# A change to a kernel

A Trainium2 kernel in Tile. Each change is traced through the code before it is run; then its result is given, and at the end why.

## The inputs

From the reference program:

~~~python
D_MODEL = 1024
BATCH = 1
SEQ = 2048
DEPTH = 1
GRID_W = 64
CTX_LEN = 256
N_HEADS_A = 8
HEAD_DIM_A = 128
WIDTH_A = N_HEADS_A * HEAD_DIM_A
QKV_CONV = 3
CHUNK = 64
WIDTH_B = 1024
N_GROUPS_B = 8
CONV_B = 3
N_DIR = 2
SPLIT_SIZES = (3 * WIDTH_A, WIDTH_A, 2 * N_DIR * N_HEADS_A, WIDTH_B, WIDTH_B, WIDTH_B, WIDTH_B, D_MODEL, D_MODEL)
IN_COLS = sum(SPLIT_SIZES)
DN_ALPHA = (2.0 * DEPTH) ** 0.25
DN_BETA = (8.0 * DEPTH) ** -0.25
LN_EPS = 1e-5
RMS_EPS = 1e-6
L2_EPS = 1e-6
kernel_name = "hybrid_gdn_shortconv_dit_block"
_first_inputs = setup_inputs
_drawn_inputs = setup_inputs
def setup_inputs(seed: int = 0) -> dict:
    key = jax.random.key(seed)
    ks = jax.random.split(key, 20)
    f32 = jnp.float32
    nrm = lambda k, shape, s: jax.random.normal(k, shape, f32) * s
    dt = jnp.exp(jax.random.uniform(ks[9], (DEPTH, N_DIR, N_HEADS_A), f32, np.log(1e-3), np.log(1e-1)))
    return {
        "x": nrm(ks[0], (BATCH, SEQ, D_MODEL), 1.0),
        "c": nrm(ks[1], (BATCH, D_MODEL), 1.0),
        "ctx": nrm(ks[2], (BATCH, CTX_LEN, D_MODEL), 1.0),
        "c_ctx": nrm(ks[3], (D_MODEL,), 1.0),
        "w_mod": nrm(ks[4], (DEPTH, D_MODEL, 3 * D_MODEL), 0.5 * D_MODEL ** -0.5),
        "b_mod": nrm(ks[5], (DEPTH, 3 * D_MODEL), 0.01),
        "w_in": nrm(ks[6], (DEPTH, D_MODEL, IN_COLS), D_MODEL ** -0.5),
        "b_in": nrm(ks[7], (DEPTH, IN_COLS), 0.01),
        "conv_qkv_w": nrm(ks[8], (DEPTH, QKV_CONV, 3 * WIDTH_A), QKV_CONV ** -0.5),
        "a_log": jnp.log(jax.random.uniform(ks[10], (DEPTH, N_DIR, N_HEADS_A), f32, 1.0, 16.0)),
        "dt_bias": dt + jnp.log(-jnp.expm1(-dt)),
        "o_norm_w": 1.0 + nrm(ks[11], (DEPTH, HEAD_DIM_A), 0.01),
        "conv_b_w": nrm(ks[12], (DEPTH, CONV_B, WIDTH_B), CONV_B ** -0.5),
        "conv_b_b": nrm(ks[13], (DEPTH, WIDTH_B), 0.01),
        "w_a": nrm(ks[14], (DEPTH, WIDTH_A, D_MODEL), DN_BETA * WIDTH_A ** -0.5),
        "w_b": nrm(ks[15], (DEPTH, WIDTH_B, D_MODEL), DN_BETA * WIDTH_B ** -0.5),
        "w_out": nrm(ks[16], (DEPTH, D_MODEL, D_MODEL), DN_BETA * D_MODEL ** -0.5),
        "ln_g": 1.0 + nrm(ks[17], (DEPTH, D_MODEL), 0.01),
        "ln_b": nrm(ks[18], (DEPTH, D_MODEL), 0.01),
    }
def setup_inputs(seed=0):
    import zlib
    import numpy as np
    out = dict(_first_inputs(seed))
    spreads = {}
    factors = {'ctx': 8.0,
     'c_ctx': 8.0,
     'b_mod': 8.0,
     'b_in': 8.0,
     'a_log': 8.0,
     'dt_bias': 5.424,
     'o_norm_w': 8.0,
     'conv_b_b': 8.0,
     'ln_g': 5.75,
     'ln_b': 5.802}
    for name, (base, spread) in spreads.items():
        noise = np.random.default_rng([zlib.crc32(name.encode()), seed]).standard_normal(out[name].shape)
        drawn = base * np.exp(spread * noise) if base else spread * noise
        out[name] = __import__('jax').numpy.asarray(drawn.astype(out[name].dtype))
    for name, factor in factors.items():
        out[name] = (out[name] * factor).astype(out[name].dtype)
    return out
def setup_inputs(seed=0):
    import zlib
    import numpy as np
    out = dict(_drawn_inputs(seed))
    spreads = {}
    factors = {'o_norm_w': 200.0,
     'conv_b_b': 200.0,
     'ln_g': 170.495,
     'ln_b': 180.538,
     'conv_b_w': 14.899,
     'w_b': 3.656}
    for name, (base, spread) in spreads.items():
        noise = np.random.default_rng([zlib.crc32(name.encode()), seed]).standard_normal(out[name].shape)
        drawn = base * np.exp(spread * noise) if base else spread * noise
        out[name] = __import__('jax').numpy.asarray(drawn.astype(out[name].dtype))
    for name, factor in factors.items():
        out[name] = (out[name] * factor).astype(out[name].dtype)
    return out
~~~

## The kernel

This version passes the check below. Parts that the changes do not touch are left out, as marked.

~~~python
from contextlib import ExitStack, contextmanager
import concourse.bass as bass
import concourse.tile as tile
from concourse import mybir
from concourse.masks import make_identity
F32 = mybir.dt.float32
FR = mybir.dt.float32r
AF = mybir.ActivationFunctionType
ALU = mybir.AluOpType
PSUM = bass.MemoryType.PSUM
DRAM = bass.MemoryType.DRAM
AXX = mybir.AxisListType.X
P = 128
D = 1024
KT = 8
H = 8
NX = 16
NCH = 18
L2_EPS = 1e-6
RMS_EPS = 1e-6
LN_EPS = 1e-5
DN_ALPHA = 2.0 ** 0.25
NEG = -1.0e30
FILL = lambda i: {-3: 24, -2: 84, -1: 56}[i] if i < 0 else 24 if i < 16 else 24 if i < 25 else 27
JOBS = [("b", t) for t in (1, 2, 0, 3)] + [("a", g) for g in range(4)]
ORDER, LATE = "1675243", "43"
GROUPS = [[6, 7, 8, 9], [4, 5, 10, 11], [2, 3, 12, 13], [0, 1, 14, 15]]
def bc(ap, n):
    return ap.to_broadcast([ap.shape[0], ap.shape[1], n])
class Kern:
    def __init__(self, tc):
        self.tc = tc
        self.nc = tc.nc
        self.es = ExitStack()
        self.due, self.tick, self.phase_of, self.pending, self.tail, self.yx = [], 0, {}, [], False, None
    def consts(self, pool, tmp):
        nc = self.nc
        ident = pool.tile([P, P], F32, name="ident")
        make_identity(nc, ident)
        self.ident = ident
        def blk(name, pat, sl, n, scale=None, **kw):
            t = pool.tile([P, n], F32, name=name)
            nc.vector.reduce_sum(t, sl(ident.rearrange(pat, **kw)), axis=mybir.AxisListType.XY if n == 1 else AXX)
            return t
        one = lambda name, b, lo, hi: blk(name, "p (a b) -> p a b", lambda v: v[:, :, lo:hi], 1, b=b)
# ... lines 46 to 65 stand in the diff
            mk = pool.tile([P, P], F32, name=f"mask{d}")
            nc.gpsimd.memset(mk, 0.0)
            nc.gpsimd.affine_select(out=mk, in_=mk, compare_op=ALU.is_ge, fill=NEG, base=0,
                                    pattern=[[st, P]], channel_multiplier=cm)
            self.mask.append(mk)
    def gdn_pools(self, es):
        tc = self.tc
        self.gb = self.pool(es, "gb", 2)
        self.g2 = es.enter_context(tc.tile_pool(name="g2", bufs=2, reuse_waits="tile"))
        self.g1 = es.enter_context(tc.tile_pool(name="g1", bufs=1, reuse_waits="tile"))
        self.pg = es.enter_context(tc.tile_pool(name="pg", bufs=2, space=PSUM, reuse_waits="tile"))
# ... lines 77 to 82 stand in the diff
        v["kT"] = self.gk.tile([P, H, P], F32, name="kT", bufs=3)
        nc.sync.dma_start(v["kT"], src["kT"])
        v["gcb"] = self.gb.tile([P, H, P], F32, name="gcb")
        nc.sync.dma_start(v["gcb"].rearrange("p h t -> p (h t)"), src["gc"])
    def visit_load_q(self, v):
        if v["latent"]:
            v["qT"] = self.g1.tile([P, H, P], F32, name="qT")
            self.nc.sync.dma_start(v["qT"], v["src"]["qT"])
    def visit_load2(self, v):
        nc, g2, d, ci = self.nc, self.g2, v["d"], v["n"]
        src = v["src"]
        v["kt"] = kt = g2.tile([P, H, P], F32, name="kt")
        nc.sync.dma_start(kt, src["k"])
        v["vh"] = g2.tile([P, H, P], F32, name="vh")
        nc.sync.dma_start(v["vh"], src["v"])
        nc.gpsimd.tensor_tensor(out=kt, in0=kt, in1=bc(v["kd8"].unsqueeze(2), P), op=ALU.mult)
    def visit_decay(self, v):
        nc, g2, d, ci = self.nc, self.g2, v["d"], v["n"]
        gcT = self.gc[:, ci, d * 8:d * 8 + 8]
        cj = self.cc[:, ci, d * 8:d * 8 + 8]
        gcb = v["gcb"]
        gl = gcb[:, :, 127 if d == 0 else 0]
        t8 = g2.tile([P, 8], F32, name="t8", bufs=4)
        nc.vector.scalar_tensor_tensor(out=t8, in0=gcT, scalar=-1.0, in1=gl, op0=ALU.mult, op1=ALU.add)
        nc.vector.tensor_scalar(out=t8, in0=t8, scalar1=0.0, scalar2=None, op0=ALU.min)
        v["kd8"] = kd8 = g2.tile([P, 8], F32, name="kd8", bufs=4)
        nc.scalar.activation(out=kd8, in_=t8, func=AF.Exp)
        nc.vector.tensor_tensor(out=kd8, in0=kd8, in1=cj, op=ALU.mult)
        v["d8"] = d8 = g2.tile([P, 8], F32, name="d8", bufs=4)
        nc.scalar.activation(out=d8, in_=gl, func=AF.Exp)
        if v["latent"]:
            v["qd"] = qd = g2.tile([P, H, P], F32, name="qd", bufs=3)
            nc.scalar.activation(out=qd, in_=gcb, func=AF.Exp)
            nc.gpsimd.tensor_tensor(out=qd, in0=qd, in1=v["qT"], op=ALU.mult)
        for h in range(H):
            nc.vector.scalar_tensor_tensor(out=gcb[:, h, :], in0=gcb[:, h, :], scalar=gcT[:, h:h + 1], in1=self.mask[d],
                                           op0=ALU.subtract, op1=ALU.min)
        nc.scalar.activation(out=gcb, in_=gcb, func=AF.Exp)
        v["cj"] = cj
    def gram(self, v, name, rhs):
        nc = self.nc
        v[name] = N = self.g2.tile([P, H, P], F32, name=name, bufs=2 if name == "N" else 3)
        kT, keep = v["kT"], v["keep"][name]
        if v["again"]:
            nc.sync.dma_start(N, keep)
            nc.vector.tensor_tensor(out=N, in0=N, in1=v["gcb"], op=ALU.mult)
            return
        for g in range(2):
            hs = slice(4 * g, 4 * g + 4)
            kk = self.pg.tile([P, 4, P], F32, name="gram")
            for h in range(4 * g, 4 * g + 4):
                nc.tensor.matmul(kk[:, h - 4 * g, :], kT[:, h, :], rhs[:, h, :], start=True, stop=True)
            if v["latent"]:
                kc = self.g1.tile([P, 4, P], F32, name="zat", bufs=2)
                co = self.cc[:, v["n"], 8 - 8 * v["d"]:16 - 8 * v["d"]]
                nc.scalar.copy(out=kc, in_=kk)
                nc.gpsimd.tensor_tensor(out=kc, in0=kc, in1=bc(co[:, hs].unsqueeze(2), P), op=ALU.mult)
                nc.sync.dma_start(keep[:, hs], kc)
# ... lines 141 to 172 stand in the diff
    def inv_w16(self, v):
        nc = self.nc
        wp = self.pi.tile([P, H, 32], F32, name="pinv")
# ... lines 176 to 185 stand in the diff
        dp = self.pi.tile([P, H, 32], F32, name="pinv")
        for h in range(H):
            for g in range(4):
                s = slice(32 * g, 32 * g + 32)
                nc.tensor.matmul(dp[s, h, :], v["w16"][s, h, :], r32[s, h, :], start=True, stop=True)
        cs = slice(16, 32) if d == 0 else slice(0, 16)
        nc.vector.scalar_tensor_tensor(out=r32[:, :, cs], in0=dp[:, :, cs], scalar=self.m16[d], in1=r32[:, :, cs],
                                       op0=ALU.mult, op1=ALU.add)
        nc.vector.transpose(self.fl(r32t), self.fl(r32))
        v["r64"] = r64 = g2.tile([P, H, 64], F32, name="r64")
        v["r64t"] = r64t = g2.tile([P, H, 64], F32, name="r64t", bufs=1)
        for hf in range(2):
            c = slice(32 * hf, 32 * hf + 32)
            nc.scalar.mul(out=r64[:, :, c], in_=r32, mul=self.m32[hf])
            nc.scalar.mul(out=r64t[:, :, c], in_=r32t, mul=self.m32[hf])
    def blocks(self, d, b):
        lo, hi = (0, 1) if d == 0 else (1, 0)
        return [(slice(2 * b * g + b * lo, 2 * b * g + b * lo + b), slice(2 * b * g + b * hi, 2 * b * g + b * hi + b))
                for g in range(P // (2 * b))]
    def inv_w32(self, v):
        nc = self.nc
        wp = self.pi.tile([P, H, 32], F32, name="pinv")
        v["w32"] = w32 = self.g2.tile([P, H, 32], F32, name="w32i", bufs=1)
        for p1, p2 in self.blocks(v["d"], 32):
            for h in range(H):
                nc.tensor.matmul(wp[p2, h, :], v["N"][p1, h, p2], v["r32t"][p1, h, :], start=True, stop=True)
        for _, p2 in self.blocks(v["d"], 32):
            with self.tc.high_priority(100):
                nc.scalar.copy(out=w32[p2], in_=wp[p2])
    def inv_d32(self, v):
        nc, d, r32, w32 = self.nc, v["d"], v["r32"], v["w32"]
        lo, hi = (0, 1) if d == 0 else (1, 0)
        dp = self.pi.tile([P, H, 32], F32, name="pinv")
        c1, c2 = slice(32 * lo, 32 * lo + 32), slice(32 * hi, 32 * hi + 32)
        blks = self.blocks(d, 32)
        for p1, p2 in blks:
            for h in range(H):
                nc.tensor.matmul(dp[p1, h, :], w32[p2, h, :], r32[p2, h, :], start=True, stop=True)
        for p1, _ in blks:
            nc.scalar.mul(out=v["r64"][p1, :, c2], in_=dp[p1], mul=-1.0)
        p1, p2 = blks[lo]
        dt = self.pi.tile([P, H, 32], F32, name="pinv")
        for h in range(H):
            nc.tensor.matmul(dt[p2, h, :], r32[p2, h, :], w32[p2, h, :], start=True, stop=True)
        nc.scalar.mul(out=v["r64t"][p2, :, c1], in_=dt[p2], mul=-1.0)
        v["R"] = R = self.g2.tile([P, H, P], F32, name="R")
        for hf in range(2):
            c = slice(64 * hf, 64 * hf + 64)
            nc.scalar.mul(out=R[:, :, c], in_=v["r64"], mul=self.m64[hf])
    def inv_w64(self, v):
        nc = self.nc
        (p1, p2), = self.blocks(v["d"], 64)
        wp = self.pi.tile([P, H, 64], F32, name="pinv")
        for h in range(H):
            nc.tensor.matmul(wp[p2, h, :], v["N"][p1, h, p2], v["r64t"][p1, h, :], start=True, stop=True)
        v["w64"] = self.g2.tile([P, H, 64], F32, name="w64", bufs=1)
        with self.tc.high_priority(100):
            nc.scalar.copy(out=v["w64"][p2], in_=wp[p2])
    def inv_d64(self, v):
# ... lines 245 to 249 left out
        nc.scalar.mul(out=v["R"][p1, :, p2], in_=dp[p1], mul=-1.0)
    def st_ks(self, v):
        if v["first"]:
# ... lines 253 to 262 left out
    def st_v(self, v, g):
        nc = self.nc
        ps = self.pst.tile([P, 4, P], F32, name="pst")
        for h in range(4 * g, 4 * g + 4):
            nc.tensor.matmul(ps[:, h - 4 * g, :], v["R"][:, h, :], v["vh"][:, h, :], start=True, stop=True)
        v["v2", g] = v2 = self.g2.tile([P, 4, P], F32, name="v2")
        with self.tc.high_priority(100):
            nc.scalar.copy(out=v2, in_=ps)
    def st_o(self, v, g):
        nc, S, v2 = self.nc, self.S[v["d"]], v["v2", g]
        if v["latent"]:
            po = self.pst.tile([P, 4, P], F32, name="pst")
            for h in range(4 * g, 4 * g + 4):
                j = h - 4 * g
                nc.tensor.matmul(po[:, j, :], v["qd"][:, h, :], S[:, h, :], start=True, stop=False)
                nc.tensor.matmul(po[:, j, :], v["QK"][:, h, :], v2[:, j, :], start=False, stop=True)
            v["o_cb"][0](g, po)
    def st_u(self, v, g):
        nc, S, v2 = self.nc, self.S[v["d"]], v["v2", g]
        pu = self.pst.tile([P, 4, P], F32, name="pst")
        for h in range(4 * g, 4 * g + 4):
            nc.tensor.matmul(pu[:, h - 4 * g, :], v["kt"][:, h, :], v2[:, h - 4 * g, :], start=True, stop=True)
        if v["first"]:
            nc.scalar.copy(out=S[:, 4 * g:4 * g + 4, :], in_=pu)
# ... lines 287 to 290 left out
    def load_w(self, src, c0, n=P):
        nc = self.nc
        raw = self.wp.tile([P, KT, n], F32, name="wraw", bufs=2)
        nc.sync.dma_start(raw, src[:, c0:c0 + n].rearrange("(k p) n -> p k n", p=P))
        return self.split_w(raw, n)
    def split_w(self, raw, n=P):
        wh = self.wp.tile([P, KT, n], FR, name="wh")
        wl = self.wp.tile([P, KT, n], FR, name="wl")
        self.split(wh, wl, raw, self.tail and self.nc.vector)
        return wh, wl
    def split(self, hi, lo, src, eng=None):
        self.nc.scalar.copy(out=hi, in_=src)
        (eng or self.nc.gpsimd).tensor_tensor(out=lo, in0=src, in1=hi.bitcast(F32), op=ALU.subtract)
    def dense(self, ps, w, a, msl=slice(None), nsl=slice(None)):
# ... lines 305 to 308 left out
            mm(ps, wh[:, k, msl], al[:, k, nsl], start=False, stop=False)
            mm(ps, wl[:, k, msl], ah[:, k, nsl], start=False, stop=(k == KT - 1))
    def build(self, I, out):
        tc, nc, es = self.tc, self.nc, self.es
        self.I = I
        x2 = I["x"][0]
        self.w_in = I["w_in"][0]
        cp = es.enter_context(tc.tile_pool(name="cp", bufs=1))
        dr = es.enter_context(tc.tile_pool(name="dr", bufs=1, space=DRAM))
        dt = lambda n, s: dr.tile(s, F32, name=n)
        lens = [512, 512, 512, 512, 256]
        self.t_d = [dt(f"td{i}", [7, P, 512]) for i in range(4)]
        self.qT_d = [dt(f"qTd{i}", [4, P, H, P]) for i in range(4)]
        self.kT_d = [dt(f"kTd{i}", [n // P, P, H, P]) for i, n in enumerate(lens)]
        self.k_d = [dt(f"kd{i}", [n // P, P, H, P]) for i, n in enumerate(lens)]
        self.v_d = [dt(f"vd{i}", [n // P, P, H, P]) for i, n in enumerate(lens)]
        self.yb_d = [dt(f"ybd{i}", [H, P, 512]) for i in range(4)]
        self.za_d = [dt(f"zad{i}", [4, P, H, P]) for i in range(4)]
        self.ga_d = [dt(f"gad{i}", [H, P, 512]) for i in range(4)]
        self.gb_d = [dt(f"gbd{i}", [H, P, 512]) for i in range(4)]
        self.mb_d = [dt(f"mbd{i}", [H, P, 512]) for i in range(4)]
        self.mg_d = [dt(f"mgd{i}", [H, P, 512]) for i in range(4)]
        self.ya_d = [dt(f"yad{i}", [H, P, 512]) for i in range(4)]
        self.o_d = [dt(f"od{i}", [P, H, P]) for i in range(NX)]
# ... lines 333 to 338 stand in the diff
        self.ngam = cp.tile([P, NCH, 16], F32, name="ngam")
        self.ssk = cp.tile([P, NCH, H], F32, name="ssk")
        self.ssq = cp.tile([P, NCH, H], F32, name="ssq")
        self.sqk = cp.tile([P, NCH, H], F32, name="sqk")
        self.eps_l2 = cp.tile([P, 1], F32, name="epsl2")
        nc.vector.memset(self.eps_l2, L2_EPS)
        nc.vector.memset(self.ssk, 0.0)
        self.eps_ln = cp.tile([P, 1], F32, name="epsln")
        nc.vector.memset(self.eps_ln, LN_EPS)
        e1, eb, ef, e2, ew = (ExitStack() for _ in range(5))
        self.projections(e1, eb, cp)
        eb.close()
        self.wp = self.pool(ew, "wp", 2, side="right")
        def settle():
            e1.close()
            self.pf = self.pool(ef, "pf", 2, space=PSUM)
            self.gdn_pools(e2)
        self.ek = ExitStack()
        fil = self.window(ew, settle)
        self.ek.close()
        e2.close()
        with ExitStack() as e3:
            self.final(e3, ew, x2, out[0], fil)
        ef.close()
        es.close()
    def pool(self, es, name, bufs=1, **kw):
        return es.enter_context(self.tc.tile_pool(name=name, bufs=bufs, reuse_waits="tile", **kw))
    def projections(self, es, eb, cp):
        nc, I = self.nc, self.I
# ... lines 368 to 376 left out
        with ExitStack() as em:
            ctx, xs = self.modulation(cp, self.pool(em, "wm", side="right"))
# ... lines 379 to 386 left out
        self.wp = self.pool(e1, "wp", 2, side="right")
# ... lines 388 to 395 left out
        for k in range(KT):
            self.turn_in(xs[0], k, 0, self.hb[0][k])
        for k in range(4):
            for kk in (k, k + 4):
                self.turn_in(xs[1], kk, 0, self.hb[1][kk])
# ... lines 401 to 407 left out
        steps = self.strassen(units)
# ... lines 409 to 411 left out
        raw = self.wp.tile([P, KT, P], F32, name="wraw")[:, :, 0:32]
# ... lines 413 to 421 left out
    def tokens_of(self, t):
        x = self.I["x"][0][t * 512:t * 512 + 512].rearrange("(b p) d -> b p d", p=P)
        at = None if t else [self.hb[1][2 * b:2 * b + 2] for b in range(4)]
        return [y for b in (0, 2) for y in self.tokens(self.st, [x[b], x[b + 1]], not t, at and at[b:b + 2])]
    def units(self, pair):
# ... lines 427 to 440 left out
        def add(c0, evac, bias=None):
            out.append(dict(c0=c0, evac=evac, bias=bias))
        def root():
            c = slice(8, 16) if pair else slice(0, NCH)
            nc.scalar.activation(out=self.sqk[:, c], in_=self.ssk[:, c], func=AF.Sqrt, bias=self.eps_l2)
        for kind, base in (("k", 8), ("v", 16), ("q", 0)):
            for h in range(0, H, 2):
                def evac(i, j, src, kind=kind, ct=base + h, h=h):
                    self.qkv_out(src, ct + i, kind, h + i, tts(j), 512)
                add((base + h) * P, evac)
# ... lines 451 to 458 left out
        def branch(m):
            xs, t = {}, {}
            col = lambda seg, i: bT[:, bcol(seg, m) + i:bcol(seg, m) + i + 1]
            c11 = lambda: ph["ev"].tile([P, 512], F32, name="c11")
            def evac_x(i, j, src):
                xs[i, j] = src
                if (i, j) == (0, 0):
                    xs[0, 0] = c11()
                    nc.scalar.activation(out=xs[0, 0], in_=src, func=AF.Identity, bias=col(0, 0))
            def evac_c(i, j, src):
                cx = src
                if (i, j) == (0, 0):
                    cx = xs[0, 0]
                    nc.vector.scalar_tensor_tensor(out=cx, in0=src, scalar=col(2, 0), in1=cx, op0=ALU.add, op1=ALU.mult)
                else:
                    nc.vector.tensor_tensor(out=cx, in0=src, in1=xs[i, j], op=ALU.mult)
# ... lines 475 to 496 left out
        first = len(out)
        for m in range(0, 8, 2):
            branch(m)
        out[first]["before"] = phase("b", open_b)
# ... lines 501 to 505 left out
        first = len(out)
# ... lines 507 to 520 left out
        out[first]["before"] = phase("g", open_g)
        if pair == 0:
            es = ExitStack()
            for q in range(4):
                def late(q=q):
                    if q == 0:
                        self.sp = self.pool(es, "sp")
                    xs = self.tokens(self.sp, [self.I["x"][0][r + q * P:r + q * P + P, :] for r in (1024, 1536)])
                    for k in range(4):
                        self.later(5 + k, lambda k=k: self.turn_pair(xs, q, k))
                out[first + 1 + 2 * q]["after"] = late
# ... lines 532 to 539 left out
    def prep_b(self, k):
        nc, hb = self.nc, self.hb
        b11, b12, b22, b21 = hb[0][k], hb[1][k], hb[1][k + 4], hb[0][k + 4]
        sub = lambda o, a, b: nc.vector.tensor_tensor(out=o, in0=a, in1=b, op=ALU.subtract)
        put = lambda c, src, eng=None: self.split(*self.B[c, k], src, eng)
# ... lines 545 to 555 left out
    def turn_pair(self, xs, q, k):
        nc = self.nc
        tp = self.pt.tile([P, 4, P], F32, name="pt")
        for i, (x, kk) in enumerate(((xs[0], k), (xs[1], k), (xs[1], k + 4), (xs[0], k + 4))):
            nc.tensor.transpose(tp[:, i, :], self.part(x, kk * P, P), self.ident)
# ... lines 561 to 563 left out
        for o, a, b in ((4, 1, 0), (1, 2, 1), (5, 2, 4), (6, 5, 3)):
            nc.vector.tensor_tensor(out=t[:, o], in0=t[:, a], in1=t[:, b], op=ALU.subtract)
# ... lines 566 to 581 left out
    def gate_rows(self, pool):
        nc, mm = self.nc, self.nc.tensor.matmul
        src = lambda i: self.I["w_mod"][0][i % KT * P:i % KT * P + P, 2048 + i // KT * 512:2560 + i // KT * 512]
        ps = last = None
        for i in range(17):
# ... lines 587 to 590 left out
            if last:
# ... lines 592 to 596 left out
                if k == KT - 1:
                    row = pool.tile([2, 512], F32, name="gw", bufs=2)
                    nc.scalar.copy(out=row, in_=ps)
# ... lines 600 to 604 left out
    def strassen(self, units):
# ... lines 606 to 608 left out
        def load(u):
            u["raw"] = []
            for kh in range(2):
                raw = ap.tile([P, 4, 256], F32, name=f"raw{kh}", bufs=2)
                nc.sync.dma_start(raw, self.w_in[512 * kh:512 * kh + 512, u["c0"]:u["c0"] + 256].rearrange("(k p) n -> p k n", p=P))
                u["raw"].append(raw)
        def sums(u, pool=nc.gpsimd):
# ... lines 616 to 618 left out
            for eng, o, a, b, op in ((pool, s1, a21, a22, ALU.add), (nc.vector, s2, s1, a11, ALU.subtract),
                                     (pool, s3, a11, a21, ALU.subtract), (nc.vector, s4, a12, s2, ALU.subtract)):
# ... lines 621 to 628 left out
        def product(u, c, ps, first, last):
            hi, lo = u["A"][c]
            for k in range(4):
                bh, bl = B[c, k]
                mm(ps, hi[:, k, :], bh, start=(first and k == 0), stop=False, skip_group_check=not first)
                mm(ps, hi[:, k, :], bl, start=False, stop=False, skip_group_check=not first)
                mm(ps, lo[:, k, :], bh, start=False, stop=(last and k == 3), skip_group_check=not first)
        def unit(u, nxt):
# ... lines 637 to 646 left out
            def combine(c, ps):
                if c == "1":
                    t["u2"] = tile("u2")
                    nc.scalar.copy(out=t["u2"], in_=ps)
# ... lines 651 to 661 left out
                elif c == "4":
                    stt(out=t["u3"], in0=t["u3"], scalar=b1, in1=ps, op0=ALU.add, op1=ALU.subtract)
# ... lines 664 to 667 left out
            for j, c in enumerate(ORDER):
# ... lines 669 to 682 left out
                else:
                    self.pending.append(post)
# ... lines 685 to 705 left out
        self.pending.append(units[-1]["close"])
    def later(self, n, fn):
        self.due.append((self.tick + n, fn))
# ... lines 709 to 714 left out
    def modulation(self, cp, wmp):
        nc, I = self.nc, self.I
        pt, pd, dma = self.pt, self.pd, nc.sync.dma_start
        cr = wmp.tile([16, P], F32, name="cr")
        dma(cr[0:8], I["c"][0].rearrange("(k p) -> k p", p=P))
        dma(cr[8:16], I["c_ctx"].rearrange("(k p) -> k p", p=P))
# ... lines 721 to 723 left out
        load = lambda k: dma(wm[k], I["w_mod"][0][k * P:(k + 1) * P, 0:2048])
        for k in range(6):
            load(k)
        rows = wmp.tile([P, 3, P], F32, name="rows")
        b_in = I["b_in"][0]
        nc.scalar.dma_start(rows[0:32, 0], b_in[0:4096].rearrange("(t p) -> t p", p=P))
        nc.scalar.dma_start(rows[32:80, 0], b_in[4128:10272].rearrange("(t p) -> t p", p=P))
        nc.scalar.dma_start(rows[0:72, 1], I["conv_qkv_w"][0].rearrange("w (t p) -> (w t) p", p=P))
        nc.scalar.dma_start(rows[72:96, 1], I["conv_b_w"][0].rearrange("w (t p) -> (w t) p", p=P))
        nc.scalar.dma_start(rows[96:104, 1], I["conv_b_b"][0].rearrange("(t p) -> t p", p=P))
        nc.scalar.dma_start(rows[104:105, 1], I["o_norm_w"])
        nc.scalar.dma_start(rows[0:24, 2], I["b_mod"][0].rearrange("(t p) -> t p", p=P))
        self.bab = cp.tile([32, 1], F32, name="bab")
        nc.scalar.dma_start(self.bab, b_in[4096:4128].unsqueeze(1))
# ... lines 738 to 740 left out
        ident = self.ident
        cst = pt.tile([P, 16], F32, name="pt")
        nc.tensor.transpose(cst, cr, ident[:16, :16])
# ... lines 744 to 752 left out
        nc.vector.tensor_tensor(out=cr4[:, :, 2:4], in0=ck, in1=cr4[:, :, 0:2].bitcast(F32), op=ALU.subtract)
        pr = [pd.tile([4, 512], F32, name="pd") for _ in range(4)]
        mm = nc.tensor.matmul
        sl = [slice(m * 512, (m + 1) * 512) for m in range(4)]
        for k in range(KT):
# ... lines 758 to 761 left out
            for m in range(4):
                if k in parts:
                    mm(pr[m], cr4[:, k, :], wh[:, sl[m]], start=False, stop=False)
                    mm(pr[m][0:2], cr4[:, k, 0:2], wl[:, sl[m]], start=False, stop=False)
                else:
                    mm(pr[m], cs4[:, k, :], wm[k][:, sl[m]], start=(k == 0), stop=(k == KT - 1))
# ... lines 768 to 770 left out
        for i, (n, t) in enumerate(((24, bmT), (80, self.biasT), (105, self.cvT))):
            i = (i + 2) % 3
            tp = pt.tile([P, n], F32, name="pt")
            nc.tensor.transpose(tp, rows[0:n, i], ident[:n, :n])
# ... lines 775 to 778 left out
        for m in range(4):
            if m % 2:
                nc.vector.tensor_copy(out=mrow[:, sl[m]], in_=pr[m])
            else:
                nc.scalar.copy(out=mrow[:, sl[m]], in_=pr[m])
        pmod = pt.tile([P, 16, 4], F32, name="pt")
        for m in range(16):
            nc.tensor.transpose(pmod[:, m, :], mrow[:, m * P:(m + 1) * P], ident[:4, :4])
        self.mods = mods = cp.tile([P, 16, 2], F32, name="mods")
        nc.vector.reduce_sum(mods, pmod.rearrange("p m (a s) -> p m s a", s=2), axis=AXX)
        nc.vector.tensor_tensor(out=mods, in0=mods, in1=bmT[:, 0:16].unsqueeze(2).to_broadcast([P, 16, 2]), op=ALU.add)
# ... lines 790 to 805 left out
    def tokens(self, pool, srcs, act=False, xs=None):
        nc, n = self.nc, len(srcs)
        xs = xs or [[pool.tile([P, D], F32, name="xt", bufs=None if pool is self.st else 2)] for _ in srcs]
        mv = pool.tile([P, n, 2], F32, name="lnmv", bufs=2)
        for b in range(n):
            w = D // len(xs[b])
            for i, x in enumerate(xs[b]):
                nc.sync.dma_start(x, srcs[b][:, i * w:i * w + w])
            st = pool.tile([P, 2, 6], F32, name="lnst", bufs=2)
            for i in range(2):
                nc.vector.bn_stats(st[:, i, :], self.part(xs[b], 512 * i, 512))
# ... lines 817 to 819 left out
        rs = self.rsqrt(pool, var)
        if act:
            nc.vector.scalar_tensor_tensor(out=var, in0=mv[:, :, 0], scalar=-1.0, in1=rs, op0=ALU.mult, op1=ALU.mult)
        for b in range(n):
            for x in xs[b]:
                if act:
                    nc.scalar.activation(out=x, in_=x, func=AF.Identity, scale=rs[:, b:b + 1], bias=var[:, b:b + 1])
                else:
                    nc.vector.tensor_scalar(out=x, in0=x, scalar1=mv[:, b, 0:1], scalar2=rs[:, b:b + 1],
                                            op0=ALU.subtract, op1=ALU.mult)
        return xs
# ... lines 831 to 842 left out
    def turn_in(self, xs, k, s, out):
        tp = (self.pd if s else self.pt).tile([P, len(xs), P], F32, name="pd" if s else "pt")
        for b in range(len(xs)):
            self.nc.tensor.transpose(tp[:, b, :], self.part(xs[b], k * P, P), self.ident)
# ... lines 847 to 857 left out
    def qkv_out(self, src, ct, kind, h, tt, n):
# ... lines 859 to 873 left out
        def turn():
            tp = self.pt.tile([P, 4, P], F32, name="pt")
            for b in range(nb):
                nc.tensor.transpose(tp[:, b, :], t[:, b * P:(b + 1) * P], self.ident)
            c0 = 4 * tt
            if kind == "v":
                tk = ev.tile([P, self.evn // P, P], F32, name="tk")
                nc.vector.tensor_tensor(out=tk[:, :nb], in0=tp[:, :nb], in1=bc(self.sqk[:, c0:c0 + nb, h:h + 1], P), op=ALU.mult)
                nc.sync.dma_start(self.v_d[tt][:, :, h, :].rearrange("b p c -> p b c"), tk[:, :nb])
            else:
                ss = self.ssk if kind == "k" else self.ssq
                jk = ev.tile([P, P], F32, name="jk", bufs=1)
                for b in range(nb):
                    nc.scalar.activation(out=jk, in_=tp[:, b, :], func=AF.Square, accum_out=ss[:, c0 + b, h:h + 1])
                if kind == "k":
                    tk = ev.tile([P, self.evn // P, P], F32, name="tk", bufs=self.evn // 256)
                    nc.scalar.copy(out=tk[:, :nb], in_=tp[:, :nb])
# ... lines 891 to 895 left out
    def load_ctx(self, ct):
        raw = self.wp.tile([P, KT, P], F32, name="wraw")
# ... lines 898 to 905 left out
    def logits_out(self, ps, tt, n):
# ... lines 907 to 909 left out
        def turn():
            tp = self.pt.tile([P, 4, 32], F32, name="pt")
            for b in range(n // P):
                nc.tensor.transpose(tp[:, b, :], ab[:, b * P:(b + 1) * P], self.ident[:32, :32])
# ... lines 914 to 933 left out
    def decays(self, g1):
        abT = self.abT
        nc, I = self.nc, self.I
        tl = lambda n: g1.tile([P, NCH, 16], F32, name=n)
# ... lines 938 to 942 left out
        rate = g1.tile([P, 16], F32, name="rate")
        dtb = g1.tile([P, 16], F32, name="dtb")
        rows = lambda t: t.unsqueeze(1).to_broadcast([P, NCH, 16])
        xg, y, z, p = tl("xg"), tl("gy"), tl("gz"), tl("gp")
        def logs():
# ... lines 948 to 950 left out
            tt(out=xg, in0=abT[:, :, 0:16], in1=rows(dtb), op=ALU.add)
# ... lines 952 to 963 left out
            stt(out=p, in0=p, scalar=-1.0, in1=rows(rate), op0=ALU.mult, op1=ALU.mult)
# ... lines 965 to 967 left out
            rk = g1.tile([P, NCH, 8], F32, name="rk")
# ... lines 969 to 972 left out
        def sums():
            gv = p.rearrange("p c (d h) -> p d c h", d=2)
            cs = self.pt.tile([P, 2, NCH, 8], F32, name="pt")
            for d in range(2):
                tr = g1.tile([P, P], F32, name=f"tri{d}")
                nc.gpsimd.memset(tr, 1.0)
                nc.gpsimd.affine_select(out=tr, in_=tr, compare_op=ALU.is_ge, fill=0.0, base=0,
                                        pattern=[[1 - 2 * d, P]], channel_multiplier=2 * d - 1)
                nc.tensor.matmul(cs[:, d], tr, gv[:, d], start=True, stop=True)
            nc.vector.tensor_copy(out=self.gc.rearrange("p c (d h) -> p d c h", d=2), in_=cs)
            nc.scalar.activation(out=self.ngam, in_=self.gc, func=AF.Exp)
            ts(self.ngam, self.ngam, -1.0, ALU.mult)
        def turn():
            flat = self.gc.rearrange("p c h -> p (c h)")
            for i in range(3):
                tp = self.pt.tile([96, P], F32, name="pt")
                nc.tensor.transpose(tp, flat[:, 96 * i:96 * i + 96], self.ident)
                row = g1.tile([96, P], F32, name="gcrow", bufs=2)
# ... lines 991 to 993 left out
    def window(self, es, settle):
        tc, nc, I = self.tc, self.nc, self.I
# ... lines 996 to 1000 left out
        def feed(src, k, eng=None):
# ... lines 1002 to 1012 left out
        def evac_a(gi, m, ps):
# ... lines 1014 to 1016 left out
            for i in range(2):
                c = ch[2 * i]
                sl = slice((c % 4) * P, (c % 4) * P + 256)
# ... lines 1020 to 1076 left out
        def src(d, n):
            tt, b = n // 4, n % 4
            s = dict(kT=self.kT_d[tt][b], k=self.k_d[tt][b], v=self.v_d[tt][b],
                     gc=self.gc_d[n, d * 1024:(d + 1) * 1024].partition_broadcast(P))
            if tt < 4:
                s["qT"] = self.qT_d[tt][b]
            return s
        order = [[16, 17] + list(range(16)), [17, 16] + list(range(15, -1, -1))]
        late = []
        def o_cb(n, again):
            op = {}
            def ahead():
                for g in range(2 if again else 0):
                    op[g] = self.g1.tile([P, 4, P], F32, name="op", bufs=2)
                    nc.sync.dma_start(op[g], self.o_d[n][:, 4 * g:4 * g + 4])
            def cb(g, po):
                hs = slice(4 * g, 4 * g + 4)
                ot = self.g1.tile([P, 4, P], F32, name="ot", bufs=3)
                if not again:
                    nc.scalar.copy(out=ot, in_=po)
                    nc.sync.dma_start(self.o_d[n][:, hs], ot)
                else:
                    nc.vector.tensor_tensor(out=ot, in0=po, in1=op[g], op=ALU.add)
                    late.append((n, hs, ot))
            return cb, ahead
        vs, seen = [], set()
# ... lines 1103 to 1109 stand in the diff
        nv = len(vs)
        fil = fillers()
        def dense(n):
            for _ in range(n):
                if next(fil, None):
                    return
        with tc.manual_schedule(engines={mybir.EngineType.PE}):
            for i in range(-3, nv):
                get = lambda k: vs[i + k] if 0 <= i + k < nv else None
                v0, v1, v2, v3 = get(0), get(1), get(2), get(3)
                nd = FILL(i)
                part = [nd * 4 // 26, nd * 4 // 26, nd * 10 // 26]
                part = part + [nd - sum(part)] if i >= -1 else [0, 0, 0, nd]
                if v0:
                    self.st_ks(v0)
                    v0["o_cb"][1]()
                if v3:
# ... lines 1127 to 1132 stand in the diff
                if v2 and v2["again"]:
                    dense(8)
                if v3:
                    self.visit_load_q(v3)
                if v1:
# ... lines 1138 to 1143 stand in the diff
                dense(part[0])
                if v0:
                    self.st_o(v0, 0)
                    self.st_u(v0, 0)
                if v1:
                    self.inv_w32(v1)
                if v0:
                    self.st_o(v0, 1)
                if v1:
                    self.inv_d32(v1)
                dense(part[1])
                if v0:
                    self.st_u(v0, 1)
                if v1:
                    self.inv_w64(v1)
                dense(part[2])
                if v1:
                    self.inv_d64(v1)
                if i == -3:
# ... lines 1163 to 1169 stand in the diff
                    n, parts = late[0][0], [late.pop(0)[1:], late.pop(0)[1:]]
                    self.norm(n, parts)
                    self.norm_out(n, parts)
                    done.add(n)
            for n, hs, o in late:
                if hs.start == 0:
                    self.norm(n, [x[1:] for x in late if x[0] == n])
                    self.norm_out(n, [x[1:] for x in late if x[0] == n])
                    done.add(n)
            return fil
    def rsqrt(self, pool, x):
        nc = self.nc
        shp = list(x.shape)
        y = pool.tile(shp, F32, name="nry", bufs=2)
        t = pool.tile(shp, F32, name="nrt", bufs=1)
        I32 = mybir.dt.int32
        nc.vector.tensor_scalar(out=y.bitcast(I32), in0=x.bitcast(I32), scalar1=-0.5, scalar2=float(0x5F3759DF), op0=ALU.mult, op1=ALU.add)
        for _ in range(3):
            nc.vector.scalar_tensor_tensor(out=t, in0=y, scalar=-0.5, in1=y, op0=ALU.mult, op1=ALU.mult)
            nc.vector.tensor_tensor(out=t, in0=t, in1=x, op=ALU.mult)
            nc.vector.scalar_tensor_tensor(out=y, in0=t, scalar=1.5, in1=y, op0=ALU.add, op1=ALU.mult)
        return y
    def norm(self, n, parts):
        nc = self.nc
        g1, g2 = self.g1, self.g2
        ms = g2.tile([P, H], F32, name="ms")
        for hs, o in parts:
            for j in range(4):
                jk = g1.tile([P, P], mybir.dt.bfloat16, name="jk")
                nc.scalar.activation(out=jk, in_=o[:, j, :], func=AF.Square, accum_out=ms[:, hs.start + j:hs.start + j + 1])
        e8 = g2.tile([P, H], F32, name="e8")
        nc.vector.tensor_scalar(out=e8, in0=self.ssq[:, n, :], scalar1=L2_EPS, scalar2=RMS_EPS * P, op0=ALU.add, op1=ALU.mult)
        nc.vector.scalar_tensor_tensor(out=ms, in0=ms, scalar=1.0 / P, in1=e8, op0=ALU.mult, op1=ALU.add)
        ms = self.rsqrt(g2, ms)
        for hs, o in parts:
            for j in range(4):
                nc.scalar.mul(out=o[:, j, :], in_=o[:, j, :], mul=ms[:, hs.start + j:hs.start + j + 1])
    def norm_out(self, n, parts):
        nc, g1 = self.nc, self.g1
        gi, = [g for g in range(4) if n in GROUPS[g]]
        sl = slice(GROUPS[gi].index(n) * P, GROUPS[gi].index(n) * P + P)
        for hs, o in parts:
            za = g1.tile([P, 4, P], F32, name="zat", bufs=2)
            nc.sync.dma_start(za, self.za_d[n // 4][n % 4][:, hs, :])
            tp = self.pg.tile([P, 4, P], F32, name="gram")
            for j in range(4):
                nc.tensor.transpose(tp[:, j, :], o[:, j, :], self.ident)
            nc.vector.scalar_tensor_tensor(out=za, in0=tp, scalar=self.cvT[:, 104:105], in1=za, op0=ALU.mult, op1=ALU.mult)
            nc.sync.dma_start(self.ya_d[gi][hs, :, sl].rearrange("h p t -> p h t"), za)
    def final(self, es, ew, x2, out2, fil):
        nc, I = self.nc, self.I
# ... lines 1221 to 1238 left out
        rows = rp.tile([3, D], F32, name="rows")
        ones = rp.tile([3, P], F32, name="ones")
        nc.vector.memset(ones, 1.0)
        nc.sync.dma_start(rows[0:2], self.gate_d)
        nc.sync.dma_start(rows[2:3], I["b_mod"][:, 2048:3072])
        go(24)
        for hf in range(2):
            cs = slice(512 * hf, 512 * hf + 512)
            pg = bank()
            mm(pg, ones, rows[:, cs], start=True, stop=True)
            nc.scalar.mul(out=gate[:, cs], in_=pg, mul=0.5)
        er.close()
        self.yx = self.pool(eo, "yx")
        def operands():
# ... lines 1253 to 1257 left out
            sub = lambda o, x, y: vec.tensor_tensor(out=o, in0=x, in1=y, op=ALU.subtract)
# ... lines 1259 to 1261 left out
            for k in range(4):
                b11, b12, b22, b21 = b4 = [b.pop((k, i)) for i in range(4)]
                put = lambda c, src, eng=None: self.split(*B[c, k], src, eng)
                for i, t in enumerate(b4):
                    cs = slice(512, D) if i in (1, 2) else slice(0, 512)
                    (gp if i % 2 else vec).tensor_tensor(out=t, in0=t, in1=gate[:, cs], op=ALU.mult)
# ... lines 1268 to 1297 left out
        A, raw, src = {}, {}, {}
# ... lines 1299 to 1308 left out
        def sums(u, eng):
# ... lines 1310 to 1313 left out
            for e, o, a, b, op in ((eng, s1, a21, a22, ALU.add), (vec, s2, s1, a11, ALU.subtract),
                                   (eng, s3, a11, a21, ALU.subtract), (vec, s4, a12, s2, ALU.subtract)):
# ... lines 1316 to 1322 left out
        vec.tensor_tensor(out=s2, in0=s2, in1=src["1"], op=ALU.subtract)
# ... lines 1324 to 1327 left out
        pools.append(self.pool(es, "o1"))
# ... lines 1329 to 1337 left out
        for u, (gi, p) in enumerate(units):
# ... lines 1339 to 1344 left out
            t = op.tile([P, 2, D], F32, name="to")
# ... lines 1346 to 1351 left out
            def put(i, j):
# ... lines 1353 to 1361 left out
                for j in range(2):
                    cs = slice(512 * j, 512 * j + 512)
                    o = part(t, i, j)
                    stt(out=o, in0=o, scalar=mv[:, 0:1], in1=lng[:, cs], op0=ALU.subtract, op1=ALU.mult)
                    stt(out=o, in0=o, scalar=mv[:, 1:2], in1=lnb[:, cs], op0=ALU.mult, op1=ALU.add)
                    nc.sync.dma_start(out2[n + i * P:n + i * P + P, cs], o)
            kept = {}
            for j, c in enumerate(ORDER):
# ... lines 1370 to 1372 left out
                first = c not in "23"
                for k in range(4):
                    bh, bl = B[c, k]
                    mm(ps, hi[:, k, :], bh, start=(first and k == 0), stop=False, skip_group_check=not first)
                    mm(ps, hi[:, k, :], bl, start=False, stop=False, skip_group_check=not first)
                    mm(ps, lo[:, k, :], bh, start=False, stop=(k == 3), skip_group_check=not first)
                if c == "1":
                    nc.scalar.copy(out=u2, in_=ps)
# ... lines 1381 to 1393 left out
                elif c == "4":
                    tt(out=u3, in0=u3, in1=ps, op=ALU.subtract)
# ... lines 1396 to 1421 left out
~~~

## The check

Each version is built for the chip and then run in the instruction-level simulator with its race detector on. The run must end, and the outputs must be finite and agree with the reference within bounds. A version can fail by a data race, a semaphore race, a deadlock, NaN or inf, wrong values, a read of memory that it has not written, or a refusal by the build. The simulator fills memory that was never written with NaN and refuses most reads of bytes that still belong to an earlier tile. Tile gives a tile its slot at its first write; tiles of one tag take their slots in the order in which the code first writes them, while other ready work may be reordered; a deadlock over slots is found when the kernel is built.

## Change 1, to the kernel above

~~~diff
--- before.py
+++ after.py
@@ -46,20 +46,6 @@
         self.m16 = [one("m16l", 32, 0, 16), one("m16h", 32, 16, 32)]
         self.m32 = [one("m32l", 64, 0, 32), one("m32h", 64, 32, 64)]
         self.m64 = [one("m64l", 128, 0, 64), one("m64h", 128, 64, 128)]
-        i16 = pool.tile([P, 16], F32, name="i16")
-        nc.vector.reduce_sum(i16, ident.rearrange("p (a b) -> p b a", b=16), axis=AXX)
-        self.i16 = i16
-        io = tmp.tile([P, 16], F32, name="io16")
-        nc.gpsimd.iota(io, pattern=[[1, 16]], base=0, channel_multiplier=0, allow_small_or_imprecise_dtypes=True)
-        idx = tmp.tile([P, 1], F32, name="idx16")
-        pr = tmp.tile([P, 16], F32, name="pr16")
-        nc.vector.tensor_tensor(out=pr, in0=i16, in1=io, op=ALU.mult)
-        nc.vector.reduce_sum(idx, pr, axis=AXX)
-        self.tri16 = []
-        for d, op in ((0, ALU.is_gt), (1, ALU.is_lt)):
-            t = pool.tile([P, 16], F32, name=f"tri{d}")
-            nc.vector.tensor_scalar(out=t, in0=io, scalar1=idx, scalar2=None, op0=op)
-            self.tri16.append(t)
         self.mask = []
         for d in range(2):
             cm, st = (-1, 1) if d == 0 else (1, -1)
@@ -77,6 +63,12 @@
         self.pi = es.enter_context(tc.tile_pool(name="pi", bufs=2, space=PSUM, reuse_waits="tile"))
         self.pst = es.enter_context(tc.tile_pool(name="pst", bufs=2, space=PSUM, reuse_waits="tile"))
         self.S = [self.g1.tile([P, H, P], F32, name=f"S{d}") for d in range(2)]
+        self.X = [self.g1.tile([64, 16, 48], F32, name=f"X{i}") for i in range(2)]
+        for x in self.X:
+            self.nc.gpsimd.memset(x, 0.0)
+        self.eye16 = self.g1.tile([64, 16, 16], F32, name="eye16")
+        self.nc.gpsimd.memset(self.eye16, 0.0)
+        self.nc.gpsimd.memset(self.eye16.rearrange("p r c -> p (r c)")[:, 0:256:17], 1.0)
     def visit_load(self, v):
         nc, g2 = self.nc, self.g2
         src = v["src"]
@@ -141,32 +133,36 @@
             for h in range(4 * g, 4 * g + 4):
                 nc.vector.scalar_tensor_tensor(out=N[:, h, :], in0=kk[:, h - 4 * g, :], scalar=v["cj"][:, h:h + 1],
                                                in1=v["gcb"][:, h, :], op0=ALU.mult, op1=ALU.mult)
-    def inv_base(self, v):
-        nc, g2, d, N = self.nc, self.g2, v["d"], v["N"]
-        v["n32"] = n32 = g2.tile([P, H, 32], F32, name="n32")
+    def inv_gather(self, v):
+        nd, dma = self.nd_d[v["at"] % 4], self.nc.sync.dma_start
         for g in range(4):
             s = slice(32 * g, 32 * g + 32)
-            nc.scalar.mul(out=n32[s], in_=N[s, :, s], mul=-1.0)
-        n16 = g2.tile([P, H, 16], F32, name="n16")
-        rows = lambda t: t.unsqueeze(1).to_broadcast([P, H, 16])
-        nc.scalar.mul(out=n16, in_=n32[:, :, 0:16], mul=self.m16[0])
-        nc.vector.scalar_tensor_tensor(out=n16, in0=n32[:, :, 16:32], scalar=self.m16[1], in1=n16, op0=ALU.mult, op1=ALU.add)
-        nc.vector.tensor_tensor(out=n16, in0=n16, in1=rows(self.tri16[d]), op=ALU.mult)
-        R = g2.tile([P, H, 16], F32, name="R16")
-        nc.gpsimd.tensor_copy(out=R, in_=rows(self.i16))
-        rb = g2.tile([P, H, 16], F32, name="rb")
+            dma(nd[:, s, :].rearrange("h q c -> q h c"), v["N"][s, :, s])
+        v["blk"] = blk = self.g2.tile([64, 16, 16], F32, name="blk")
+        nv = nd.rearrange("h (a b r) (e c) -> (h a) b r e c", b=2, r=16, e=2)
+        for b in range(2):
+            dma(blk[32 * b:32 * b + 32], nv[:, b, :, b, :])
+    def inv_solve(self, v):
+        nc, g2, d, blk = self.nc, self.g2, v["d"], v["blk"]
+        v["X"] = X = self.X[v["at"] % 2]
+        nc.gpsimd.tensor_copy(out=X[:, :, 16:32], in_=self.eye16)
         for i in (range(15, 0, -1) if d == 0 else range(0, 15)):
-            c0, c1 = (i, 16) if d == 0 else (0, i + 1)
-            w = c1 - c0
-            rbv = rb.rearrange("p h c -> p (h c)")[:, 0:H * w].rearrange("p (h c) -> p h c", c=w)
-            nc.vector.stream_shuffle(rbv, R[:, :, c0:c1], [i] * 16 + [16 + i] * 16)
-            nc.vector.tensor_tensor(out=rbv, in0=rbv, in1=bc(n16[:, :, i:i + 1], w), op=ALU.mult)
-            nc.vector.tensor_tensor(out=R[:, :, c0:c1], in0=R[:, :, c0:c1], in1=rbv, op=ALU.add)
+            rs, cs = (slice(0, i), slice(i, 16)) if d == 0 else (slice(i + 1, 16), slice(0, i + 1))
+            xs = slice(16 + cs.start, 16 + cs.stop)
+            nr, w = rs.stop - rs.start, cs.stop - cs.start
+            pr = g2.tile([64, 64], F32, name="pr")[:, 0:nr * w].rearrange("p (r c) -> p r c", c=w)
+            nc.vector.tensor_tensor(out=pr, in0=blk[:, rs, i:i + 1].to_broadcast([64, nr, w]),
+                                    in1=X[:, i:i + 1, xs].to_broadcast([64, nr, w]), op=ALU.mult)
+            nc.vector.tensor_tensor(out=X[:, rs, xs], in0=X[:, rs, xs], in1=pr, op=ALU.subtract)
         v["r32"] = r32 = g2.tile([P, H, 32], F32, name="r32")
-        for hf in range(2):
-            nc.scalar.mul(out=r32[:, :, 16 * hf:16 * hf + 16], in_=R, mul=self.m16[hf])
-        v["r32t"] = r32t = g2.tile([P, H, 32], F32, name="r32t")
-        nc.vector.transpose(self.fl(r32t), self.fl(r32))
+        rd = self.rd_d[v["at"] % 4]
+        rv = rd.rearrange("h (a b r) c -> (h a) b r c", b=2, r=16)
+        for b in range(2):
+            nc.sync.dma_start(rv[:, b], X[32 * b:32 * b + 32, :, 16 - 16 * b:48 - 16 * b])
+        nc.sync.dma_start(r32, rd.rearrange("h p c -> p h c"))
+    def inv_turn(self, v):
+        v["r32t"] = r32t = self.g2.tile([P, H, 32], F32, name="r32t")
+        self.nc.vector.transpose(self.fl(r32t), self.fl(v["r32"]))
     @staticmethod
     def fl(t):
         return t.rearrange("p h c -> p (h c)")
@@ -176,10 +172,10 @@
         for h in range(H):
             for g in range(4):
                 s = slice(32 * g, 32 * g + 32)
-                nc.tensor.matmul(wp[s, h, :], v["n32"][s, h, :], v["r32t"][s, h, :], start=True, stop=True)
+                nc.tensor.matmul(wp[s, h, :], v["N"][s, h, s], v["r32t"][s, h, :], start=True, stop=True)
         v["w16"] = self.g2.tile([P, H, 32], F32, name="w16", bufs=1)
         with self.tc.high_priority(100):
-            nc.scalar.copy(out=v["w16"], in_=wp)
+            nc.scalar.mul(out=v["w16"], in_=wp, mul=-1.0)
     def inv_d16(self, v):
         nc, g2 = self.nc, self.g2
         d, r32, r32t = v["d"], v["r32"], v["r32t"]
@@ -333,6 +329,8 @@
         self.kk_d = [dt(f"kkd{i}", [P, H, P]) for i in range(NX)]
         self.kq_d = [dt(f"kqd{i}", [P, H, P]) for i in range(NX)]
         self.gc_d = dt("gcd", [NCH, 16 * P])
+        self.nd_d = [dt(f"nd{i}", [H, P, 32]) for i in range(4)]
+        self.rd_d = [dt(f"rd{i}", [H, P, 32]) for i in range(4)]
         self.gate_d = dt("gated", [2, D])
         self.gc = cp.tile([P, NCH, 16], F32, name="gc")
         self.cc = cp.tile([P, NCH, 16], F32, name="cc")
@@ -1103,7 +1101,7 @@
         for s in range(18):
             for d in range(2):
                 n = order[d][s]
-                vs.append(dict(d=d, n=n, latent=n < 16, first=s == 0, src=src(d, n), o_cb=o_cb(n, n < 16 and n in seen),
+                vs.append(dict(at=len(vs), d=d, n=n, latent=n < 16, first=s == 0, src=src(d, n), o_cb=o_cb(n, n < 16 and n in seen),
                                again=n < 16 and n in seen,
                                keep=dict(N=self.kk_d[n], QK=self.kq_d[n]) if n < 16 else dict(N=None, QK=None)))
                 seen.add(n)
@@ -1127,6 +1125,7 @@
                     self.visit_load(v3)
                 if v1:
                     self.visit_load2(v1)
+                    self.inv_turn(v1)
                     self.inv_w16(v1)
                 if v2 and v2["latent"]:
                     self.gram(v2, "QK", v2["qT"])
@@ -1138,6 +1137,8 @@
                     self.inv_d16(v1)
                 if v3:
                     self.visit_decay(v3)
+                if v2:
+                    self.inv_solve(v2)
                 if v0:
                     self.st_v(v0, 0)
                     self.st_v(v0, 1)
@@ -1163,7 +1164,7 @@
                     dense(part[3])
                 if v3:
                     self.gram(v3, "N", v3["kT"])
-                    self.inv_base(v3)
+                    self.inv_gather(v3)
                 if i > -3:
                     dense(part[3])
                 while late and late[0][0] != v0["n"]:
~~~

### Trace

1. The hunks in order.
 - `consts`: drops `i16`, `io16`, `idx16`, `pr16`, `tri16`; `tmp` loses its printed users.
 - `gdn_pools`: adds `X0`, `X1` `[64, 16, 48]` and `eye16` `[64, 16, 16]` in `g1`, with Pool memsets.
 - `inv_base` becomes `inv_gather` (N to `nd` to `blk`), `inv_solve` (X to `rd` to `r32`) and `inv_turn` (`r32t`). Tags `n32`, `n16`, `R16`, `rb` go; `blk`, `pr` come.
 - `inv_w16`: stationary operand is now `N[s, h, s]`, with the sign moved to the evacuation.
 - `build`: four `nd` and four `rd` DRAM tiles `[8, 128, 32]`.
 - `vs`: a field `at`. The loop gets `inv_turn(v1)`, `inv_solve(v2)`, `inv_gather(v3)`.

2. Constants. `i16` and `tri16` had readers in the removed `inv_base`; no other printed line reads them. `tmp` may now be an empty pool; the call of `consts` is left out. `mask` and `m16` stay. In the eye, `[:, 0:256:17]` gives 0, 17, ..., 255, which is 16 elements, each 16r + r: the diagonal. The full memset to 0.0 comes first on the same tile, an overlap Tile orders.

3. Gather. `N[s, :, s]` is `[32, 8, 32]` at partitions 0, 32, 64 or 96. The destination, permuted to q h c, has steps 32, 4096, 1 and counts 32, 8, 32. Shapes agree, and the SBUF side takes partitions from dim 0 only, as the Trainium skill's DMA page demands. Both branches of `gram` fill all of N first: the `again` branch by DMA and multiply, the other by eight head writes.

4. Return from DRAM. In `h (a b r) (e c)`, a = 4, b = 2, r = 16. The step of a is 32·32 = 1024 and that of h is 4096 = 4·1024, so `(h a)` merges into 32 entries of step 1024. `nv[:, b, :, b, :]` is `[32, 16, 16]`: rows 16b.. and columns 16b.. of each 32-block, the diagonal 16-blocks. It lands in `blk[32 * b:32 * b + 32]`, so partition = 32b + 4h + a, and all 64 partitions are written.

5. Can the read of `nd` overtake its four writes? DMAs on one queue are not ordered by issue, as the Trainium skill's DMA page warns; a completion wait is needed. `nd` is a Tile DRAM tile, so the read-after-write gets a semaphore. The views are of that same tile and cover bytes of all four writes. Reuse after four visits meets the same tracking for write-after-read. Closed by `self.nd_d = [dt(...)]`.

6. Solve, d = 0. Trip i = 15: rs 0:15, cs 15:16, nr·w = 15. Trip i = 8: 8·8 = 64, exactly the width of `pr`. Trip i = 1: 1·15. For d = 1, i = 0: rs 1:16, cs 0:1, 15; i = 7: 8·8 = 64; i = 14: 1·15. No trip exceeds 64, and the product's elements are all written before the subtract reads them.

7. Is the unmasked `blk` harmful? The old code masked with column > row for d = 0 and column < row for d = 1. The new one takes column i at rows 0:i, or rows i+1:16: the same strict triangle. Its diagonal is never read. The update `X[rs] -= blk[rs, i] * X[i]` equals R += (-N)·R[i]. Row i is final when used: for d = 0, trips above i have finished it. Columns outside cs of row i are zero in the identity-started triangle. Same inverse.

8. Operands. `blk[:, rs, i:i+1]` broadcasts a last dim of 1; `X[:, i:i+1, xs]` broadcasts a middle dim of 1, each to `[64, nr, w]`. Both inputs start at partition 0, so the differing-quadrant hang of VectorE cannot arise here. The subtract is in place with identical patterns, and row i lies outside rs. Each dependent VectorE pair shares `pr` or `X`, so Tile supplies the waits. Pool's copy writes only SBUF.

9. Zero margins. `16 - 16 * b:48 - 16 * b` is 16:48 for b = 0, giving [X | 0], and 0:32 for b = 1, giving [0 | X]. Columns 0:16 and 32:48 are zeroed once, and every later write stays in 16:32 (xs runs at most 16 to 32). So row-half b holds its block in column-half b, as `m16[hf]` used to make it. `rv[:, b]` is `[32, 16, 32]` with the same h, a order, matching 32 source partitions. `rd` is fully covered, 32·16·32·2 = 32768 elements, then read as p h c `[128, 8, 32]` into `r32`.

10. Reuse of X. Visits 0, 2, 4 use X0. The Pool copy of visit 2 must wait for both DMAs out of X0 from visit 0; the tile is persistent and tracked. `rd` has the same cover over its four-visit cycle.

11. `inv_w16`. Formerly (-N)ᵀ·r32t copied; now Nᵀ·r32t scaled by -1.0: equal values. Operand `N[s, h, s]` is 32 partitions by 32 columns, row and column tiles aligned at 32g. The old `n32` took the same N elements, diagonal blocks included, so what the masked `cs` update later reads is unchanged.

12. Life of tiles. Visit 0: gather at i = -3, solve at i = -2, turn and w16 at i = -1. N has 2 buffers: visit 0 writes at the end of -3, visit 1 at the end of -2, visit 2 at the end of -1, after `inv_w64(v1)`, the last printed reader of visit 0's N. `blk`: visit 0's is read at i = -2 by the solve; visit 2's needs that slot at the end of -1. `r32`: visit 2's solve at i = 0 takes visit 0's slot, whose last reader `inv_d32` ran at i = -1. `r32t` is now born at i = -1 and last read by `inv_w32` in that trip.

13. Could the fixed PE order deadlock? At i = -1, `inv_w16` waits for the transpose, that for the `rd` load, that for the solve of i = -2, that for gather and gram of i = -3. Every link points backwards in code, so no cycle appears. For the last visit 35, turn is at i = 34 and solve at i = 33; `if v2:` and `if v1:` cover the tail.

14. Space per partition: added 2·3072 + 1024 + 2·1024 + 2·256 = 9728 bytes; removed in `g2` 2·1024 + 3·2·512 = 5120 bytes, plus 192 bytes of constants in `pool`. Net about 4.4 KB before padding. The total cannot be formed from the printed lines. No PSUM tag changes.

15. Weighing. Layout, triangle, sign, lifetimes and waits all close. The riskiest new access is the DRAM round trip with regrouped views, closed by both ends being views of one Tile DRAM tile. Left over are the unseen SBUF total, a possibly empty `tmp` pool and the builder's handling of the stepped slice. The forecast is a pass, with a build refusal for space as the main alternative.

Verdict before the run: it passes the check (chance of passing: 82 in 100).

### Result

The version passed the check. It also gave the right result on a Trainium2 chip.

## Why change 1 passed

A near version was refused by the build:

~~~text
ValueError: I-15585: neuron-cc cannot compile the DMA traced at kernel.py:140. Its destination access pattern on blk_15584 is [[16, 16], [256, 8], [1, 16]] ([step, count] in elements, after Bass reshaped it to match the other side), starting at element 0. Dim 0 has a step of 16, but dim 0 on SB visits partitions, which are 256 elements apart in this tensor. To stay inside one partition, make that partition dim 0 with a count of 1 and put the steps in later dims, for example tile[p : p + 1, :].rearrange("o (a b) -> o a b", b=...). To visit several partitions, step a multiple of 256 elements, or issue one DMA for each step of dim 0.
  line 1413, in kernel: r = _run(nc, [arrays], core_ids=[0])
~~~

From that version to this one:

~~~diff
--- before.py
+++ after.py
@@ -135,8 +135,12 @@
                                                in1=v["gcb"][:, h, :], op0=ALU.mult, op1=ALU.mult)
     def inv_gather(self, v):
+        nd, dma = self.nd_d[v["at"] % 4], self.nc.sync.dma_start
+        for g in range(4):
+            s = slice(32 * g, 32 * g + 32)
+            dma(nd[:, s, :].rearrange("h q c -> q h c"), v["N"][s, :, s])
         v["blk"] = blk = self.g2.tile([64, 16, 16], F32, name="blk")
-        for b in range(8):
-            s = slice(16 * b, 16 * b + 16)
-            self.nc.sync.dma_start(blk[8 * b:8 * b + 8].rearrange("h r c -> r h c"), v["N"][s, :, s])
+        nv = nd.rearrange("h (a b r) (e c) -> (h a) b r e c", b=2, r=16, e=2)
+        for b in range(2):
+            dma(blk[32 * b:32 * b + 32], nv[:, b, :, b, :])
     def inv_solve(self, v):
         nc, g2, d, blk = self.nc, self.g2, v["d"], v["blk"]
@@ -152,7 +156,9 @@
             nc.vector.tensor_tensor(out=X[:, rs, xs], in0=X[:, rs, xs], in1=pr, op=ALU.subtract)
         v["r32"] = r32 = g2.tile([P, H, 32], F32, name="r32")
-        for b in range(8):
-            c = 16 - 16 * (b % 2)
-            nc.sync.dma_start(r32[16 * b:16 * b + 16], X[8 * b:8 * b + 8, :, c:c + 32].rearrange("h r c -> r h c"))
+        rd = self.rd_d[v["at"] % 4]
+        rv = rd.rearrange("h (a b r) c -> (h a) b r c", b=2, r=16)
+        for b in range(2):
+            nc.sync.dma_start(rv[:, b], X[32 * b:32 * b + 32, :, 16 - 16 * b:48 - 16 * b])
+        nc.sync.dma_start(r32, rd.rearrange("h p c -> p h c"))
     def inv_turn(self, v):
         v["r32t"] = r32t = self.g2.tile([P, H, 32], F32, name="r32t")
@@ -324,4 +330,6 @@
         self.kq_d = [dt(f"kqd{i}", [P, H, P]) for i in range(NX)]
         self.gc_d = dt("gcd", [NCH, 16 * P])
+        self.nd_d = [dt(f"nd{i}", [H, P, 32]) for i in range(4)]
+        self.rd_d = [dt(f"rd{i}", [H, P, 32]) for i in range(4)]
         self.gate_d = dt("gated", [2, D])
         self.gc = cp.tile([P, NCH, 16], F32, name="gc")
~~~

The easiest place to break was the move between row-per-partition N and the solver's layout, where `blk` puts block `32b + 4h + a` on a partition and its 16 rows along the free dimension. The near version did it straight from N in eight DMAs, one for each 16-row block, each with the destination `blk[8 * b:8 * b + 8].rearrange("h r c -> r h c")`. The message prints its destination as [[16, 16], [256, 8], [1, 16]]: dim 0 steps 16 elements inside a partition, while the 256-element partition step sits in dim 1. The rule comes from the message, and the Trainium skill's DMA page also takes the partition from dim 0. That page says such a pattern builds and runs but mis-addresses, with only the plain transposed form rejected; here the build refused it. The near version's `X[8 * b:8 * b + 8, :, c:c + 32].rearrange("h r c -> r h c")` has the same form on the source side. The message does not name it (not run).

The passing version puts the permutation on the DRAM side: `nd[:, s, :].rearrange("h q c -> q h c")`, `nv[:, b, :, b, :]`, `rv[:, b]` and `rd.rearrange("h p c -> p h c")`. The SBUF sides, `v["N"][s, :, s]`, `blk[32 * b:32 * b + 32]`, the plain slice of `X` and `r32`, all keep partitions in dim 0. `nd_d` and `rd_d` are Tile tiles, so Tile orders each read after its writes.

The trace in hindsight. The forecast was right. Steps 3, 4 and 9 decided it through the counts and the partition map, and step 5 through the wait. Step 3 names the dim 0 rule, but only for the N side; steps 4 and 9 match the shapes of `blk`, `X` and `r32` without applying it to them, although `blk` is where the near version broke. The pass settles three doubts left in step 15: the SBUF total fits, `tmp` without its printed users is accepted, and the stepped slice `0:256:17` builds. Step 14's sum recounts to 9728 added against 5120 and 192 removed, net 4416 bytes. Step 12 rests partly on the left-out lines of `inv_d64`, and step 2 on unseen readers of the removed constants.

To carry over. When a DMA re-lays an SBUF tile so that rows and partitions trade places, check on the SBUF side of every such DMA that dim 0 of the access pattern still steps whole partitions after each `rearrange`. If a DRAM tile carries the permutation instead, check that both transfers are views of the same Tile tile.
